# A change to a kernel

A Trainium2 kernel in Tile. Each change is traced through the code before it is run; then its result is given, and at the end why.

## The inputs

From the reference program:

~~~python
D_MODEL = 1024
BATCH = 1
SEQ = 1024
DEPTH = 1
DEC_BATCH = 8
DEC_SEQ = 16
PAST_LEN = 512
CHUNK = 64
EPS = 1e-6
SSD_HEADS = 16
SSD_HEAD_DIM = 64
D_SSM = SSD_HEADS * SSD_HEAD_DIM
SSD_GROUPS = 2
D_STATE = 128
CONV_W = 4
D_CONV = D_SSM + 2 * SSD_GROUPS * D_STATE
FOX_HEADS = 8
FOX_HEAD_DIM = 64
D_FOX = FOX_HEADS * FOX_HEAD_DIM
Q_BLOCK = 128
D_MIX = D_SSM + D_FOX
SPLIT_SIZES = (D_SSM, D_CONV, SSD_HEADS, D_FOX, D_FOX, D_FOX, FOX_HEADS)
D_IN_PROJ = sum(SPLIT_SIZES)
D_FF = 4 * D_MODEL
kernel_name = "hybrid_ssd_fox_streaming_step"
_first_inputs = setup_inputs
_narrow_inputs = setup_inputs
~~~

The reference program's inputs, by name, type and shape:

~~~text
x_prompt: float32 [1, 1024, 1024]
x_sample: float32 [8, 16, 1024]
cache_k: float32 [1, 8, 512, 8, 64]
cache_v: float32 [1, 8, 512, 8, 64]
cache_logf: float32 [1, 8, 512, 8]
state_ssm: float32 [1, 8, 16, 64, 128]
state_conv: float32 [1, 8, 3, 1536]
norm1_w: float32 [1, 1024]
w_in: float32 [1, 1024, 4120]
conv_w: float32 [1, 4, 1536]
conv_b: float32 [1, 1536]
dt_bias: float32 [1, 16]
A_log: float32 [1, 16]
D_skip: float32 [1, 16]
ssd_norm_w: float32 [1, 1024]
f_bias: float32 [1, 8]
q_norm_w: float32 [1, 64]
k_norm_w: float32 [1, 64]
w_out: float32 [1, 1536, 1024]
norm2_w: float32 [1, 1024]
w_up: float32 [1, 1024, 4096]
w_down: float32 [1, 4096, 1024]
~~~

## The kernel

This version passes the check below. Parts that the changes do not touch are left out, as marked.

~~~python
from contextlib import contextmanager
import concourse.bass as bass
import concourse.tile as tile
from concourse import mybir
F32 = mybir.dt.float32
F32R = mybir.dt.float32r
I32 = mybir.dt.int32
AF = mybir.ActivationFunctionType
ALU = mybir.AluOpType
AX = mybir.AxisListType
PSUM = bass.MemoryType.PSUM
DRAM = bass.MemoryType.DRAM
P = 128
D_MODEL = 1024
SEQ = 1024
NB = 8
TS = 16
PAST = 512
T = SEQ + NB * TS
NT = T // P
NTP = SEQ // P
TB = 384
NTB = T // TB
KD = D_MODEL // P
HS = 16
HF = 8
DF = 4096
EPS = 1e-6
NEG = -1e30
class Trunk:
    def __init__(self, nc, tc, I, O):
        self.nc, self.tc, self.I, self.O = nc, tc, I, O
        self.n = 0
    def pool(self, name, bufs=1, side="left", space=None):
        kw = dict(name=name, bufs=bufs, reuse_waits="tile")
        if space is not None:
            kw["space"] = space
        else:
            kw["side"] = side
        g = self.tc.tile_pool(**kw)
        return g
    def t(self, pool, shape, dt, tag, bufs=None):
        self.n += 1
        kw = {} if bufs is None else {"bufs": bufs}
        return pool.tile(shape, dt, tag=tag, name=f"{tag}_{self.n}", **kw)
    def psum(self, tag):
        return self.t(self.pp[tag], [P, 512], F32, tag)
    def small(self):
        i = self.iu
        self.iu = (i + 1) % (4 * len(self.pu))
        return self.pu[i % len(self.pu)][:, (i // len(self.pu)) * P:(i // len(self.pu) + 1) * P]
    @contextmanager
    def later(self, by=1000000):
        self.tc.cur_priority += by
        try:
            yield
        finally:
            self.tc.cur_priority -= by
    def rsqrt(self, pool, v, out, n):
        nc = self.nc
        ti = self.t(pool, [P, n], I32, "rs_i")
        y = self.t(pool, [P, n], F32, "rs_y")
        a = self.t(pool, [P, n], F32, "rs_a")
        xh = self.t(pool, [P, n], F32, "rs_x")
        nc.vector.tensor_scalar(ti, v.bitcast(I32), 1, None, op0=ALU.logical_shift_right)
        nc.vector.tensor_scalar(y.bitcast(I32), ti, -1.0, float(0x5F3759DF), op0=ALU.mult, op1=ALU.add)
        nc.vector.tensor_scalar(xh, v, -0.5, None, op0=ALU.mult)
        for it in range(3):
            nc.vector.tensor_tensor(a, y, y, op=ALU.mult)
            nc.vector.tensor_tensor(a, a, xh, op=ALU.mult)
            nc.vector.scalar_tensor_tensor(out if it == 2 else y, a, 1.5, y, op0=ALU.add, op1=ALU.mult)
    def split(self, src, n, raw_pool, pool, tag, bufs, lo="v"):
        nc = self.nc
        raw = self.t(raw_pool, [P, n], F32, "wraw")
        nc.sync.dma_start(raw, src)
        w = self.t(pool, [P, 2, n], F32R, tag, bufs)
        nc.scalar.activation(w[:, 0, :], raw, AF.Copy)
        eng = nc.vector if lo == "v" else nc.gpsimd
        eng.tensor_tensor(w[:, 1, :], raw, w[:, 0, :].bitcast(F32), op=ALU.subtract)
        return w
    def mm(self, out, lhsT, rhs, start, stop):
        self.nc.tensor.matmul(out, lhsT, rhs, start=start, stop=stop)
    def consts(self):
        nc, I = self.nc, self.I
        p = self.cp0
        c = self.c = {}
        ones = c["ones"] = self.t(p, [P, P], F32, "ones")
        nc.vector.memset(ones, 1.0)
        ident = c["ident"] = self.t(p, [P, P], F32, "ident")
        nc.gpsimd.affine_select(ident, ones, pattern=[[-1, P]], compare_op=ALU.is_equal,
                                fill=0.0, base=0, channel_multiplier=1)
        p = self.c2
        tri = c["tri"] = self.t(p, [P, P], F32, "tri")
        nc.gpsimd.affine_select(tri, ones, pattern=[[1, P]], compare_op=ALU.is_ge,
                                fill=0.0, base=0, channel_multiplier=-1)
        sl = c["sl"] = self.t(p, [P, P], F32, "sl")
        nc.gpsimd.affine_select(sl, ones, pattern=[[-1, P]], compare_op=ALU.is_gt,
                                fill=0.0, base=0, channel_multiplier=1)
        bon = c["bon"] = self.t(self.cp, [P, P], F32, "bon")
        nc.gpsimd.affine_select(bon, ones, pattern=[[-TS, NB], [0, TS]], compare_op=ALU.is_ge,
                                fill=0.0, base=0, channel_multiplier=1)
        nc.gpsimd.affine_select(bon, bon, pattern=[[TS, NB], [0, TS]], compare_op=ALU.is_ge,
                                fill=0.0, base=TS - 1, channel_multiplier=-1)
        btri = c["btri"] = self.t(p, [P, P], F32, "btri")
        nc.gpsimd.affine_select(btri, bon, pattern=[[1, P]], compare_op=ALU.is_ge,
                                fill=0.0, base=0, channel_multiplier=-1)
        self.w1 = self.t(self.c2, [P, KD], F32, "w1")
        nc.sync.dma_start(self.w1, I["n1w"])
    def load_x(self, tb, pr):
        nc, I = self.nc, self.I
        xh = self.t(self.xp, [P, 2, KD, TB], F32R, f"xh{tb}")
        self.xh.append(xh)
        for kp in range(KD // 2):
            x = self.t(pr, [P, 2, TB], F32, "x", 3)
            nc.sync.dma_start(x, I["xT"][tb, :, 2 * kp:2 * kp + 2, :])
            for j in range(2):
                k = 2 * kp + j
                nc.scalar.activation(xh[:, 0, k, :], x[:, j, :], AF.Copy, scale=self.w1[:, k:k + 1])
                nc.vector.scalar_tensor_tensor(xh[:, 1, k, :], x[:, j, :], self.w1[:, k:k + 1],
                                               xh[:, 0, k, :].bitcast(F32), op0=ALU.mult, op1=ALU.subtract)
            with self.later(300):
                nc.scalar.activation(x, x, AF.Square)
                if kp == 0:
                    acc = self.t(pr, [P, TB], F32, "sqacc", 1)
                    nc.vector.tensor_tensor(acc, x[:, 0, :], x[:, 1, :], op=ALU.add)
                else:
                    nc.vector.tensor_tensor(acc, acc, x[:, 0, :], op=ALU.add)
                    nc.vector.tensor_tensor(acc, acc, x[:, 1, :], op=ALU.add)
            yield
        ps = self.psum("t")
        for j in range(3):
            self.mm(ps[:, j:j + 1], acc[:, j * P:(j + 1) * P], self.c["ones"][:, 0:1], True, True)
        v = self.t(pr, [P, 3], F32, "ssum", 2)
        nc.vector.tensor_scalar(v, ps[:, 0:3], 1.0 / D_MODEL, EPS, op0=ALU.mult, op1=ALU.add)
# ... lines 135 to 138 left out
    def bcast_tok(self, pool, r, out):
        nc = self.nc
        ps = self.psum("t")
        for j in range(3):
            dg = self.t(pool, [P, P], F32, "diag", 2)
            nc.vector.tensor_scalar(dg, self.c["ident"], r[:, j:j + 1], None, op0=ALU.mult)
            self.mm(ps[:, j * P:(j + 1) * P], self.c["ones"], dg, True, True)
        nc.scalar.activation(out, ps[:, :TB], AF.Copy)
    def qkv(self):
        nc, I, O, c = self.nc, self.I, self.O, self.c
# ... lines 149 to 214 left out
                                nc.tensor.transpose(ps[:, j * P:(j + 1) * P], qkv[:, i0 + j, w * P:(w + 1) * P], c["ident"])
# ... lines 216 to 235 left out
                nc.tensor.transpose(ps[:, 0:P], qkv[:, NT - 1, 0:P], c["ident"])
                nc.tensor.transpose(ps[:, P:2 * P], qkv[:, NT - 1, P:2 * P], c["ident"])
# ... lines 238 to 240 left out
    def gates(self):
        nc, I, O, c = self.nc, self.I, self.O, self.c
        with self.pool("g1", 1) as p:
            N = NT * 24
# ... lines 245 to 269 left out
        nc, I, c = self.nc, self.I, self.c
        cp, dp = self.cp, self.dp
# ... lines 272 to 301 left out
            nc.tensor.transpose(pt[:, 0:P], fl(acs)[:, 0:128], c["ident"])
            nc.tensor.transpose(pt[0:HS, P:2 * P], fl(acs)[:, 128:144], c["ident"])
# ... lines 304 to 323 left out
            nc.tensor.transpose(pt[0:64, 0:P], fl(self.cF), c["ident"])
            nc.tensor.transpose(pt[0:HF, P:2 * P], cn, c["ident"])
# ... lines 326 to 346 left out
                nc.tensor.transpose(pt[0:64, j * P:(j + 1) * P], nk[:, j, :], c["ident"])
# ... lines 348 to 351 left out
        nc, I, O, c = self.nc, self.I, self.O, self.c
        dp = self.dp
        wp, wr, p = self.wp, self.wr, self.dtmp
        for cb in order:
# ... lines 356 to 414 left out
    def fox_prompt(self):
        nc, c = self.nc, self.c
        p = self.fsp
        if True:
            for g in range(4):
# ... lines 420 to 429 left out
                for i in range(NTP):
                    W = (i + 1) * P
# ... lines 432 to 437 left out
                    for h in range(2):
                        D = self.t(p, [P, SEQ], F32, "D", 5)
# ... lines 440 to 458 left out
                        else:
                            nc.scalar.activation(D[:, :W], D[:, :W], AF.Copy, scale=sl)
                        pt = self.t(p, [P, SEQ], F32, "pt", 3)
                        for a in range(np_):
                            lo, hi = a * 512, min(W, a * 512 + 512)
                            ps = self.psum("t")
                            for j in range(lo, hi, P):
                                nc.tensor.transpose(ps[:, j - lo:j - lo + P], D[:, j:j + P], c["ident"])
                            if h == 0:
                                nc.scalar.activation(pt[:, lo:hi], ps[:, :hi - lo], AF.Copy)
                            else:
                                nc.vector.tensor_copy(pt[:, lo:hi], ps[:, :hi - lo])
                        pts.append(pt)
                    o = (i % 4) * P
                    for j in range(i + 1):
                        for h in range(2):
                            self.mm(po[64 * h:64 * h + 64, o:o + P], v[:, j, 64 * h:64 * h + 64],
                                    pts[h][:, j * P:(j + 1) * P], j == 0, j == i)
                    if i % 4 == 3:
                        st = self.t(p, [P, 2, 512], F32R, "st", 1)
                        nc.scalar.activation(st[:, 0, :], po, AF.Copy)
                        nc.vector.tensor_tensor(st[:, 1, :], po, st[:, 0, :].bitcast(F32), op=ALU.subtract)
                        nc.sync.dma_start(self.mFd[g][:, :, (i - 3) * P:(i + 1) * P], st.bitcast(F32))
                    yield 0.7 * (i + 1)
    def fox_sample(self):
        nc, I, c = self.nc, self.I, self.c
        p = self.fsp
        if True:
            qb = self.t(p, [P, 4, NB, 32], F32, "qb", 1)
            nc.gpsimd.memset(qb, 0.0)
            q4 = self.qTs.rearrange("p g (b t) -> p g b t", t=TS)
            nc.vector.tensor_copy(qb[0:64, :, :, 0:TS], q4[0:64])
# ... lines 491 to 494 left out
            mk0 = self.t(p, [TS, TS], F32, "mk0", 1)
            nc.gpsimd.memset(mk0, 0.0)
            nc.gpsimd.affine_select(mk0, mk0, pattern=[[-1, TS]], compare_op=ALU.is_ge, fill=NEG, base=0, channel_multiplier=1)
            mkd = self.t(self.dp, [TS, TS], F32, "mkd")
            nc.sync.dma_start(mkd, mk0)
            for h in range(HF):
                sl = slice(h * TS, (h + 1) * TS)
                nc.sync.dma_start(cq[sl, :], self.cnTd[0, h].rearrange("(b t) -> t b", t=TS))
                nc.sync.dma_start(nbn[sl].rearrange("p b t -> p (b t)"), self.cnTd[1, h].partition_broadcast(TS))
                nc.sync.dma_start(mk[sl, :], mkd)
            psn = self.psum("s")
            for b in range(NB):
                for g in range(4):
                    self.mm(psn[32 * g:32 * g + 32, b * TS:(b + 1) * TS], qb[:, g, b, :],
                            self.kTs[:, g, b * TS:(b + 1) * TS], True, True)
            ln = self.t(p, [P, NB, TS], F32, "ln", 1)
            nc.vector.tensor_tensor(nbn, nbn, cq.unsqueeze(2).to_broadcast([P, NB, TS]), op=ALU.add)
# ... lines 512 to 514 left out
            for b in range(NB):
# ... lines 516 to 521 left out
                D = self.t(p, [P, PAST + P], F32, "D")
                for h in range(HF):
                    nc.sync.dma_start(D[h * TS:(h + 1) * TS, 0:PAST], self.nckTd[b * HF + h].partition_broadcast(TS))
                nc.gpsimd.memset(D[:, PAST:], 0.0)
                ps = self.psum("s")
                for g in range(4):
                    self.mm(ps[32 * g:32 * g + 32, :], qb[:, g, b, :], kt[g], True, True)
                sm = self.t(p, [P, 8], F32, "sm")
                nc.vector.tensor_scalar(D[:, 0:PAST], D[:, 0:PAST], cq[:, b:b + 1], None, op0=ALU.add)
                nc.vector.tensor_tensor_reduce(D[:, 0:PAST], ps, D[:, 0:PAST], 1.0, -3.4e38,
                                               op0=ALU.add, op1=ALU.max, accum_out=sm[:, 0:1])
                nc.vector.tensor_reduce(sm[:, 1:2], ln[:, b, :], axis=AX.X, op=ALU.max)
                nc.vector.tensor_reduce(sm[:, 2:3], sm[:, 0:2], axis=AX.X, op=ALU.max, negate=True)
                nc.scalar.activation(D[:, 0:PAST], D[:, 0:PAST], AF.Exp, bias=sm[:, 2:3], accum_out=sm[:, 3:4])
                dn = D[:, PAST + b * TS:PAST + (b + 1) * TS]
                nc.scalar.activation(dn, ln[:, b, :], AF.Exp, bias=sm[:, 2:3], accum_out=sm[:, 4:5])
                nc.vector.tensor_tensor(sm[:, 5:6], sm[:, 3:4], sm[:, 4:5], op=ALU.add)
                nc.vector.reciprocal(sm[:, 5:6], sm[:, 5:6])
                nc.vector.tensor_scalar(D, D, sm[:, 5:6], None, op0=ALU.mult)
                pt = self.t(p, [P, 5, P], F32, "pt")
                ps = self.psum("t")
                for j in range(4):
                    nc.tensor.transpose(ps[:, j * P:(j + 1) * P], D[:, j * P:(j + 1) * P], c["ident"])
                nc.scalar.activation(pt[:, 0:4, :].rearrange("p a b -> p (a b)"), ps, AF.Copy)
                ps = self.small()
                nc.tensor.transpose(ps, D[:, PAST:], c["ident"])
                nc.vector.tensor_copy(pt[:, 4, :], ps)
                po = self.small()
                for j in range(5):
                    for g in range(4):
                        rhs = v[j][:, g * P:(g + 1) * P] if j < 4 else self.vs[:, g, :]
                        self.mm(po[32 * g:32 * g + 32, :], pt[:, j, 32 * g:32 * g + 32], rhs, j == 0, j == 4)
                ot = self.t(p, [P, P], F32, "ot")
                nc.vector.tensor_copy(ot, po)
                ps = self.small()
                nc.tensor.transpose(ps, ot, c["ident"])
                p4 = ps.rearrange("p (g x) -> p g x", x=32)
                nc.vector.tensor_copy(oS[0:64, :, b * TS:(b + 1) * TS], p4[0:64, :, 0:TS])
                nc.vector.tensor_copy(oS[64:128, :, b * TS:(b + 1) * TS], p4[64:128, :, TS:32])
                yield 3.4
            for g in range(4):
                st = self.t(p, [P, 2, P], F32R, "st", 2)
                nc.scalar.activation(st[:, 0], oS[:, g], AF.Copy)
                nc.vector.tensor_tensor(st[:, 1], oS[:, g], st[:, 0].bitcast(F32), op=ALU.subtract)
                nc.sync.dma_start(self.mFd[g][:, :, SEQ:T], st.bitcast(F32))
            yield 0.1
    def ssd_load(self, g, ch, sx, nb):
        nc, p = self.nc, self.sp
        acsT = self.acsTd.rearrange("(c h) t -> c h t", h=HS)
        M = self.t(p, [P, 8, P], F32, "M", 3)
        nc.sync.dma_start(M, acsT[ch, 8 * g:8 * g + 8, :].partition_broadcast(P))
        bt = self.t(p, [P, P], F32, "bt", 3)
        nc.sync.dma_start(bt, self.bcD[g][ch])
        ct = self.t(p, [P, P], F32, "ct" + sx, nb)
        nc.sync.dma_start(ct, self.bcD[2 + g][ch])
        x = self.t(p, [P, 4, P], F32, "x", 3)
        nc.sync.dma_start(x, self.xD[g][ch].rearrange("b p t -> p b t"))
        E = self.t(p, [P, 4, P], F32, "E" + sx, nb)
        a2 = acsT[ch, 8 * g:8 * g + 8, :].rearrange("(j e) t -> e j t", e=2)
        for e in range(2):
            nc.sync.dma_start(E[64 * e:64 * e + 64], a2[e].partition_broadcast(64))
        return M, bt, ct, x, E
    def ssd_diag(self, g, ch, sx, nb):
        nc, c, p = self.nc, self.c, self.sp
        smp = ch == NTP
        M, bt, ct, x, E = self.ssd_load(g, ch, sx, nb)
        nc.gpsimd.affine_select(M, M, pattern=[[0, 8], [1, P]], compare_op=ALU.is_ge, fill=NEG, base=0, channel_multiplier=-1)
        if smp:
            M4 = M.rearrange("p h (b t) -> p h b t", t=TS)
            nc.gpsimd.affine_select(M4, M4, pattern=[[0, 8], [-TS, NB], [0, TS]], compare_op=ALU.is_ge, fill=NEG,
                                    base=0, channel_multiplier=1)
        for h in range(8):
            nc.scalar.activation(M[:, h, :], M[:, h, :], AF.Exp, bias=self.nacs[:, ch, 8 * g + h:8 * g + h + 1])
        nc.scalar.activation(E, E, AF.Exp)
        ps = self.small()
        self.mm(ps, bt, ct, True, True)
        cb = self.t(p, [P, P], F32, "cb", 2)
        nc.scalar.activation(cb, ps, AF.Copy)
        ps = self.small()
        nc.tensor.transpose(ps, bt, c["ident"])
        bk = self.t(p, [P, P], F32, "bk" + sx, nb)
        nc.scalar.activation(bk, ps, AF.Copy)
        nc.vector.tensor_tensor(M, M, cb.unsqueeze(1).to_broadcast([P, 8, P]), op=ALU.mult)
        ps = self.psum("t")
        for j in range(4):
            nc.tensor.transpose(ps[:, j * P:(j + 1) * P], x[:, j, :], c["ident"])
        xd = self.t(p, [P, 8, 64], F32, "xd", 2)
        nc.vector.tensor_tensor(xd, ps.rearrange("p (h d) -> p h d", d=64),
                                self.dt[:, ch, 8 * g:8 * g + 8].unsqueeze(2).to_broadcast([P, 8, 64]), op=ALU.mult)
        xt = self.t(p, [P, 8, 64], F32, "xt" + sx, nb)
        nc.gpsimd.tensor_tensor(xt, xd, self.tail[:, ch, 8 * g:8 * g + 8].unsqueeze(2).to_broadcast([P, 8, 64]), op=ALU.mult)
        pd = self.psum("o")
        for j in range(4):
            for e in range(2):
                h = 2 * j + e
                self.mm(pd[64 * e:64 * e + 64, j * P:(j + 1) * P], xd[:, h, :], M[:, h, :], True, True)
        y = self.t(p, [P, 4, P], F32, "y" + sx, 1 if smp else 3)
        pd4 = pd.rearrange("p (a b) -> p a b", b=P)
        for j in range(4):
            nc.vector.scalar_tensor_tensor(y[:, j, :], x[:, j, :], self.dsk[:, 4 * g + j:4 * g + j + 1], pd4[:, j, :],
                                           op0=ALU.mult, op1=ALU.add)
        return y, ct, E, bk, xt.rearrange("p h d -> p (h d)")
    def ssd(self, g, ch, st):
        nc, O, p = self.nc, self.O, self.sp
        y, ct, E, bk, xt = self.ssd_diag(g, ch, "", 2)
        if ch > 0:
            po = self.psum("s")
            for j in range(4):
                self.mm(po[:, j * P:(j + 1) * P], st[0][:, j * P:(j + 1) * P], ct, True, True)
            nc.vector.tensor_tensor(E, po.rearrange("p (a b) -> p a b", b=P), E, op=ALU.mult)
            nc.vector.tensor_tensor(y, y, E, op=ALU.add)
        pn = self.psum("t")
        self.mm(pn, bk, xt, True, True)
        sn = self.t(p, [P, 512], F32, f"st{g}", 2)
        if ch == 0:
            nc.vector.tensor_copy(sn, pn)
        else:
            nc.gpsimd.tensor_tensor(sn.rearrange("p (h d) -> p h d", d=64), st[0].rearrange("p (h d) -> p h d", d=64),
                                    self.dec[:, ch, 8 * g:8 * g + 8].unsqueeze(2).to_broadcast([P, 8, 64]), op=ALU.mult)
            nc.vector.tensor_tensor(sn, pn, sn, op=ALU.add)
        st[0] = sn
        if ch == NTP - 1:
            nc.sync.dma_start(O["pssm"][:, g * 512:(g + 1) * 512], sn)
        return y
    def ssd_sample(self):
        nc, I, O, c, p = self.nc, self.I, self.O, self.c, self.sp
        gs = []
        for g in range(2):
            gs.append(self.ssd_diag(g, NTP, f"s{g}", 1))
            yield
        self.ysmp = [a[0] for a in gs]
        for b in range(NB):
            ts = slice(b * TS, (b + 1) * TS)
            for g in range(2):
                y, ct, E, bk, xt = gs[g]
                sb = self.t(p, [P, 512], F32, "sb", 2)
                nc.sync.dma_start(sb, I["ssT"][b, :, g * 512:(g + 1) * 512])
                po = self.small()
                for j in range(4):
                    self.mm(po[:, j * TS:(j + 1) * TS], sb[:, j * P:(j + 1) * P], ct[:, ts], True, True)
                nc.vector.tensor_tensor(E[:, :, ts], po[:, 0:4 * TS].rearrange("p (a b) -> p a b", b=TS), E[:, :, ts], op=ALU.mult)
                nc.vector.tensor_tensor(y[:, :, ts], y[:, :, ts], E[:, :, ts], op=ALU.add)
                bkb = self.t(p, [P, P], F32, "bkb", 2)
                nc.gpsimd.tensor_scalar(bkb, bk, c["bon"][:, b * TS:b * TS + 1], 1.0, op0=ALU.mult, op1=ALU.mult)
                pn = self.psum("t")
                self.mm(pn, bkb, xt, True, True)
                s8 = sb.rearrange("p (h d) -> p h d", d=64)
                nc.gpsimd.tensor_tensor(s8, s8, self.decs[:, b, 8 * g:8 * g + 8].unsqueeze(2).to_broadcast([P, 8, 64]), op=ALU.mult)
                nc.vector.tensor_tensor(sb, pn, sb, op=ALU.add)
                nc.scalar.dma_start(O["sssm"][b, :, g * 512:(g + 1) * 512], sb)
                yield
    def mix_ssd(self, ch, ys):
        nc = self.nc
        p = self.mtp
        tb, o = ch // 3, (ch % 3) * P
        if o == 0:
            self.mx.append([self.t(self.mxp, [P, 2, 4, TB], F32R, "mx", 3) for g in range(2)])
        sqs = []
        for g in range(2):
            y = ys[g]
            z = self.t(p, [P, 4, P], F32, "z", 2)
            nc.sync.dma_start(z, self.zD[g][ch].rearrange("j p t -> p j t"))
            nc.vector.tensor_tensor(y, y, z, op=ALU.mult)
            nc.scalar.activation(z, y, AF.Square)
            sqs.append(self.t(p, [P, P], F32, "sq", 2))
            nc.vector.tensor_reduce(sqs[g], z.rearrange("p j t -> p t j"), axis=AX.X, op=ALU.add)
        ps = self.small()
        for g in range(2):
            self.mm(ps[:, g:g + 1], sqs[g], self.c["ones"][:, 0:1], True, True)
        v = self.t(p, [P, 2], F32, "v", 2)
        rv = self.t(p, [P, 2], F32, "rv", 2)
        nc.vector.tensor_scalar(v, ps[:, 0:2], 0.25 / 512, EPS, op0=ALU.mult, op1=ALU.add)
        self.rsqrt(p, v, rv, 2)
        for g in range(2):
            ps = self.small()
            y, mx = ys[g], self.mx[tb][g]
            dg = self.t(p, [P, P], F32, "diag", 1)
            nc.vector.tensor_scalar(dg, self.c["ident"], rv[:, g:g + 1], None, op0=ALU.mult)
            self.mm(ps, self.c["ones"], dg, True, True)
            for j in range(4):
                nc.vector.scalar_tensor_tensor(y[:, j, :], y[:, j, :], self.snw[:, 4 * g + j:4 * g + j + 1],
                                               ps, op0=ALU.mult, op1=ALU.mult)
            nc.scalar.activation(mx[:, 0, :, o:o + P], y, AF.Copy)
            nc.vector.tensor_tensor(mx[:, 1, :, o:o + P], y, mx[:, 0, :, o:o + P].bitcast(F32), op=ALU.subtract)
    def out_fox(self, tb):
        nc = self.nc
        p = self.fop
        mx = []
        for k in range(4):
            mx.append(self.t(p, [P, 2, TB], F32R, "mf", 4))
            nc.sync.dma_start(mx[k].bitcast(F32), self.mFd[k][:, :, tb * TB:(tb + 1) * TB])
        for m in range(KD):
            w = self.split(self.I["wof"][m], 512, self.wr3, self.wp3, "w", 4, "g")
            xx = self.t(p, [P, TB], F32, "xx", 2)
            nc.sync.dma_start(xx, self.I["xT"][tb, :, m, :])
            ps = self.psum("d")
            for k in range(4):
                o = k * P
                self.mm(ps[:, :TB], w[:, 0, o:o + P], mx[k][:, 0, :], k == 0, False)
                self.mm(ps[:, :TB], w[:, 0, o:o + P], mx[k][:, 1, :], False, False)
                self.mm(ps[:, :TB], w[:, 1, o:o + P], mx[k][:, 0, :], False, k == 3)
            nc.vector.tensor_tensor(xx, ps[:, :TB], xx, op=ALU.add)
            nc.scalar.dma_start(self.x2d[tb][:, m, :], xx)
    def out_ssd(self, tb):
        nc = self.nc
        nc.sync.dma_start(self.x2[tb], self.x2d[tb])
        for m in range(KD):
            ws = [self.split(self.I["wos"][m, :, i * 512:(i + 1) * 512], 512, self.wr3, self.wp3, "w", 4, "g")
                  for i in range(2)]
            ps = self.psum("d")
            for k in range(8):
                w, o = ws[k // 4], (k % 4) * P
# ... lines 734 to 740 left out
    def norm2_block(self, tb, m):
# ... lines 742 to 744 left out
        w = self.w2[:, m:m + 1]
        nc.scalar.activation(xw[:, 0, m, :], x, AF.Copy, scale=w)
        nc.vector.scalar_tensor_tensor(xw[:, 1, m, :], x, w, xw[:, 0, m, :].bitcast(F32), op0=ALU.mult, op1=ALU.subtract)
        if m == 0:
            nc.scalar.activation(acc, x, AF.Square)
        else:
            sq = self.t(p, [P, TB], F32, "n2s", 1)
            nc.scalar.activation(sq, x, AF.Square)
            nc.vector.tensor_tensor(acc, acc, sq, op=ALU.add)
        if m == KD - 1:
            ps = self.psum("t")
            for j in range(3):
                self.mm(ps[:, j:j + 1], acc[:, j * P:(j + 1) * P], self.c["ones"][:, 0:1], True, True)
            v = self.t(p, [P, 3], F32, "n2v", 2)
            rv = self.t(p, [P, 3], F32, "n2r", 2)
# ... lines 760 to 762 left out
    def mlp(self):
        nc, I, O = self.nc, self.I, self.O
        NG = DF // 512
        wp, wr = self.wp3, self.wr3
        with self.pool("mh", 6) as hp, self.pool("mt", 2) as p:
            hid = {}
            def up(f):
                ws = [self.split(I["wu"][f, :, i * 512:(i + 1) * 512], 512, wr, wp, "w", 4) for i in range(2)]
                h = hid[f] = self.t(hp, [P, 2, T], F32R, "h")
                for tb in range(NTB):
                    ps = self.psum("d")
                    xw = self.xw[tb]
                    for k in range(KD):
# ... lines 776 to 783 left out
                    nc.vector.scalar_tensor_tensor(r, r, 0.0, r, op0=ALU.max, op1=ALU.mult)
                    nc.scalar.activation(h[:, 0, ts], r, AF.Copy)
                    nc.gpsimd.tensor_tensor(h[:, 1, ts], r, h[:, 0, ts].bitcast(F32), op=ALU.subtract)
            def down(g):
                for m in range(KD):
                    w = self.split(I["wd"][g, :, m * 512:(m + 1) * 512], 512, wr, wp, "w", 4)
                    for tb in range(NTB):
                        ts = slice(tb * TB, (tb + 1) * TB)
                        ps = self.psum("s")
                        for k in range(4):
                            o = k * P
# ... lines 795 to 806 left out
            for g in range(NG):
# ... lines 808 to 811 left out
                if g + 1 < NG:
                    up(4 * g + 6)
                    up(4 * g + 7)
    def weave(self, dense, chain):
        for _ in chain:
            pass
        with self.later():
            for _ in dense:
                pass
    def build(self):
        nc, tc, I, O = self.nc, self.tc, self.I, self.O
        from contextlib import ExitStack
        from itertools import chain
        with ExitStack() as es:
            self.cp0 = es.enter_context(self.pool("const0"))
            c1 = ExitStack()
            self.cp = cp = c1.enter_context(self.pool("const1", 1, "right"))
            self.dp = dp = es.enter_context(self.tc.tile_pool(name="dram", bufs=1, space=DRAM))
            pb = es.enter_context(self.pool("psb", 2, space=PSUM))
            s12 = ExitStack()
            pc = s12.enter_context(self.pool("psc", 2, space=PSUM))
            self.pp = {"d": pb, "t": pb, "s": pc, "o": pc}
            ld = lambda pl, nm, shape, src: (lambda t: (nc.sync.dma_start(t, src), t)[1])(self.t(pl, shape, F32, nm))
            self.rstd1 = self.t(cp, [P, NT], F32, "rstd1")
            self.dt = self.t(cp, [P, NT, HS], F32, "dt")
            self.lf = self.t(cp, [P, NT, HF], F32, "lf")
            self.acs = self.t(cp, [P, NT, HS], F32, "acs")
            self.nacs = self.t(cp, [P, NT, HS], F32, "nacs")
            self.tail = self.t(cp, [P, NT, HS], F32, "tail")
            self.dec = self.t(cp, [P, NTP, HS], F32, "dec")
            self.decs = self.t(cp, [P, NB, HS], F32, "decs")
            self.cF = self.t(cp, [P, NTP, HF], F32, "cF")
            self.dsk = ld(cp, "dsk", [P, 8], I["dsk"])
            self.snw = ld(cp, "snw", [P, 8], I["snw"])
            nc.vector.tensor_scalar(self.snw, self.snw, 0.5, None, op0=ALU.mult)
            self.w2 = self.t(self.cp0, [P, KD], F32, "w2")
            nc.sync.dma_start(self.w2, I["n2w"])
            self.qTs = self.t(cp, [P, 4, P], F32, "qTs")
            self.kTs = self.t(cp, [P, 4, P], F32, "kTs")
            self.vs = self.t(cp, [P, 4, P], F32, "vs")
            self.xD = [self.t(dp, [NT, 4, P, P], F32, f"xD{g}") for g in range(2)]
            self.zD = [self.t(dp, [NT, 4, P, P], F32, f"zD{g}") for g in range(2)]
            self.bcD = [self.t(dp, [NT, P, P], F32, f"bcD{g}") for g in range(4)]
            self.x2d = [self.t(dp, [P, KD, TB], F32, f"x2d{tb}") for tb in range(NTB)]
            self.mFd = [self.t(dp, [P, 2, T], F32, f"mFd{g}") for g in range(4)]
            xs = ExitStack()
            self.xp = xs.enter_context(self.pool("xh", 1, "right"))
            self.r1b = self.t(self.xp, [P, T], F32, "r1b")
            self.c2 = self.xp
            self.consts()
            self.dtf = self.t(self.c2, [P, NT, 24], F32, "dtf")
            self.bias24 = self.t(self.c2, [P, 24], F32, "bias24")
            nc.sync.dma_start(self.bias24, I["bias24"].partition_broadcast(P))
            self.qkv()
            self.scans()
            ws = ExitStack()
            self.wp = ws.enter_context(self.pool("wc", 4, "right"))
            self.wr = ws.enter_context(self.pool("wcr", 3, "right"))
            self.dz = ws.enter_context(self.pool("dz", 1, "right"))
            with self.pool("dx", 1, "right") as self.dtmp, self.pool("fx", 2) as self.fsp:
                self.cwh = ld(self.dtmp, "cwh", [P, 12, 4], I["cw"])
                self.cbh = ld(self.dtmp, "cbh", [P, 12], I["cb"])
                self.cprev = ld(self.dtmp, "cprev", [P, 12, NB, 3], I["sconv"])
                nc.vector.tensor_scalar(self.cwh, self.cwh, 0.5, None, op0=ALU.mult)
                nc.vector.tensor_scalar(self.cbh, self.cbh, 0.5, None, op0=ALU.mult)
                self.pcv = self.t(self.dtmp, [P, 12, 3], F32, "pcv")
                self.scv = self.t(self.dtmp, [P, 12, NB, 3], F32, "scv")
                self.weave(self.dense_in([16, 17, 18, 19] + list(range(8, 16))), self.fox_prompt())
                nc.sync.dma_start(O["pconv"], self.pcv)
                nc.sync.dma_start(O["sconv_o"], self.scv)
            s12.close()
            s3 = ExitStack()
            pc = s3.enter_context(self.pool("ps1", 1, space=PSUM))
            self.pp = {"d": pb, "t": pb, "s": pc, "o": pc}
            self.pu, self.iu = [self.t(pc, [P, 512], F32, f"u{i}") for i in range(2)], 0
            x2s, p3 = ExitStack(), ExitStack()
            self.wp3 = x2s.enter_context(self.pool("w", 4))
            self.wr3 = x2s.enter_context(self.pool("wr", 3))
            self.fop = p3.enter_context(self.pool("fo", 2))
            self.fsp = p3.enter_context(self.pool("fs", 2))
            with self.later():
                for _ in self.dense_in(range(8)):
                    pass
            ws.close()
            xs.close()
            ws = ExitStack()
            self.mxp = ws.enter_context(self.pool("mx", 1, "right"))
            self.sp = p3.enter_context(self.pool("ssd", 2))
            self.mtp = p3.enter_context(self.pool("mt", 1))
            self.mx = []
            fs, smp = self.fox_sample(), self.ssd_sample()
            st = [[None], [None]]
            for ch in range(NTP):
                next(fs, None)
                next(fs, None)
                ys = [self.ssd(g, ch, st[g]) for g in range(2)]
                self.mix_ssd(ch, ys)
                for _ in range(3):
                    next(smp, None)
                if ch == NTP - 2:
                    for _ in chain(fs, smp):
                        pass
                    self.mix_ssd(NTP, self.ysmp)
            with self.later():
                for tb in range(NTB):
                    self.out_fox(tb)
            p3.close()
            x2p = x2s.enter_context(self.pool("x2", 1))
            self.n2p = x2p
            self.n2a = [self.t(x2p, [P, TB], F32, f"n2a{tb}") for tb in range(NTB)]
            self.x2 = [self.t(x2p, [P, KD, TB], F32, f"x2{tb}") for tb in range(NTB)]
            xwp = x2s.enter_context(self.pool("xw", 1))
            self.xw = [self.t(xwp, [P, 2, KD, TB], F32R, f"xw{tb}") for tb in range(NTB)]
            self.r2b = self.t(xwp, [P, T], F32, "r2b")
            with self.later():
                for tb in range(NTB):
                    self.out_ssd(tb)
            ws.close()
            c1.close()
            s3.close()
            with self.pool("psm", 2, space=PSUM) as pc:
                self.pp = {"d": pb, "s": pc}
                self.mlp()
            x2s.close()
def layout(inp):
    import numpy as np
# ... lines 938 to 942 left out
    oz, oc, od, oq, ok, ov, of = 0, 1024, 2560, 2576, 3088, 3600, 4112
    gs = []
    for i in range(4):
# ... lines 946 to 948 left out
        m = np.concatenate(cols, 1)
        gs.append(m.reshape(KD, P, -1).transpose(1, 0, 2).reshape(P, -1))
    a["wq0"] = gs[0]
    a["wq"] = np.stack(gs[1:])
    ch = w[:, :2560].reshape(KD, P, 20, P).transpose(2, 1, 0, 3)
    a["wch"] = ch.reshape(20, P, KD * P)
    a["n1w"] = g["norm1_w"][0].reshape(KD, P).T
    a["qkw"] = np.stack([g["q_norm_w"][0], g["k_norm_w"][0]])
# ... lines 957 to 962 left out
    a["alog"] = g["A_log"][0]
    a["clf"] = g["cache_logf"][0].reshape(NB, 4, P, HF).transpose(2, 1, 0, 3).reshape(P, 4, NB * HF)
    a["ckT"] = g["cache_k"][0].reshape(NB, PAST, 4, P).transpose(0, 3, 2, 1)
    a["cv"] = g["cache_v"][0].reshape(NB, 4, P, 512).transpose(0, 2, 1, 3)
    a["ssT"] = g["state_ssm"][0].reshape(NB, 1024, P).transpose(0, 2, 1)
    a["sconv"] = g["state_conv"][0].reshape(NB, 3, 12, P).transpose(3, 2, 0, 1)
    a["cw"] = g["conv_w"][0].reshape(4, 12, P).transpose(2, 1, 0)
    a["cb"] = g["conv_b"][0].reshape(12, P).T
    a["dsk"] = np.repeat(g["D_skip"][0], 64).reshape(8, P).T
    a["snw"] = g["ssd_norm_w"][0].reshape(8, P).T
    a["bias24"] = np.concatenate([g["dt_bias"][0], g["f_bias"][0]])
    return {k: np.ascontiguousarray(v) for k, v in a.items()}
OUTS = {"yT": (D_MODEL, T), "kx": (NT, P, 512), "vx": (NT, P, 512), "lf": (P, NT, HF), "pssm": (P, 1024),
        "sssm": (NB, P, 1024), "pconv": (P, 12, 3), "sconv_o": (P, 12, NB, 3)}
def kernel(**inputs):
# ... lines 978 to 982 left out
    I = {k: nc.dram_tensor("in_" + k, v.shape, mybir.dt.from_np(v.dtype), kind="ExternalInput").ap()
         for k, v in arrays.items()}
    O = {k: nc.dram_tensor("out_" + k, s, F32, kind="ExternalOutput").ap() for k, s in OUTS.items()}
    with tile.TileContext(nc, schedule_with_timeline_sim=True) as tc:
        Trunk(nc, tc, I, O).build()
    res = _run(nc, [{"in_" + k: v for k, v in arrays.items()}], core_ids=[0]).results[0]
    r = {k: res["out_" + k] for k in OUTS}
    y = r["yT"].T
    k = r["kx"].reshape(T, HF, 64)
    v = r["vx"].reshape(T, HF, 64)
    lf = r["lf"].transpose(1, 0, 2).reshape(T, HF)
    c = np.ascontiguousarray
    return (c(y[:SEQ]).reshape(1, SEQ, D_MODEL), c(y[SEQ:]).reshape(NB, TS, D_MODEL),
            c(k[:SEQ]).reshape(1, 1, SEQ, HF, 64), c(v[:SEQ]).reshape(1, 1, SEQ, HF, 64),
            c(lf[:SEQ]).reshape(1, 1, SEQ, HF),
            c(r["pssm"].T).reshape(1, 1, HS, 64, P),
            c(r["pconv"].transpose(2, 1, 0)).reshape(1, 1, 3, 12 * P),
            c(k[SEQ:]).reshape(1, NB, TS, HF, 64), c(v[SEQ:]).reshape(1, NB, TS, HF, 64),
            c(lf[SEQ:]).reshape(1, NB, TS, HF),
            c(r["sssm"].transpose(0, 2, 1)).reshape(1, NB, HS, 64, P),
            c(r["sconv_o"].transpose(2, 3, 1, 0)).reshape(1, NB, 3, 12 * P))
~~~

## The check

Each version is built for the chip and then run in the instruction-level simulator with its race detector on. The run must end, and the outputs must be finite and agree with the reference within bounds. A version can fail by a data race, a semaphore race, a deadlock, NaN or inf, wrong values, a read of memory that it has not written, or a refusal by the build. The simulator fills memory that was never written with NaN and refuses most reads of bytes that still belong to an earlier tile. Tile gives a tile its slot at its first write; tiles of one tag take their slots in the order in which the code first writes them, while other ready work may be reordered; a deadlock over slots is found when the kernel is built.

## Change 1, to the kernel above

~~~diff
--- before.py
+++ after.py
@@ -45,10 +45,6 @@
         return pool.tile(shape, dt, tag=tag, name=f"{tag}_{self.n}", **kw)
     def psum(self, tag):
         return self.t(self.pp[tag], [P, 512], F32, tag)
-    def small(self):
-        i = self.iu
-        self.iu = (i + 1) % (4 * len(self.pu))
-        return self.pu[i % len(self.pu)][:, (i // len(self.pu)) * P:(i // len(self.pu) + 1) * P]
     @contextmanager
     def later(self, by=1000000):
         self.tc.cur_priority += by
@@ -543,17 +539,17 @@
                 for j in range(4):
                     nc.tensor.transpose(ps[:, j * P:(j + 1) * P], D[:, j * P:(j + 1) * P], c["ident"])
                 nc.scalar.activation(pt[:, 0:4, :].rearrange("p a b -> p (a b)"), ps, AF.Copy)
-                ps = self.small()
+                ps = self.psum("c")[:, 0:P]
                 nc.tensor.transpose(ps, D[:, PAST:], c["ident"])
                 nc.vector.tensor_copy(pt[:, 4, :], ps)
-                po = self.small()
+                po = self.psum("m")[:, 0:P]
                 for j in range(5):
                     for g in range(4):
                         rhs = v[j][:, g * P:(g + 1) * P] if j < 4 else self.vs[:, g, :]
                         self.mm(po[32 * g:32 * g + 32, :], pt[:, j, 32 * g:32 * g + 32], rhs, j == 0, j == 4)
                 ot = self.t(p, [P, P], F32, "ot")
                 nc.vector.tensor_copy(ot, po)
-                ps = self.small()
+                ps = self.psum("c")[:, 0:P]
                 nc.tensor.transpose(ps, ot, c["ident"])
                 p4 = ps.rearrange("p (g x) -> p g x", x=32)
                 nc.vector.tensor_copy(oS[0:64, :, b * TS:(b + 1) * TS], p4[0:64, :, 0:TS])
@@ -593,14 +589,13 @@
         for h in range(8):
             nc.scalar.activation(M[:, h, :], M[:, h, :], AF.Exp, bias=self.nacs[:, ch, 8 * g + h:8 * g + h + 1])
         nc.scalar.activation(E, E, AF.Exp)
-        ps = self.small()
-        self.mm(ps, bt, ct, True, True)
+        ps = self.psum("c")
+        self.mm(ps[:, 0:P], bt, ct, True, True)
+        nc.tensor.transpose(ps[:, P:2 * P], bt, c["ident"])
         cb = self.t(p, [P, P], F32, "cb", 2)
-        nc.scalar.activation(cb, ps, AF.Copy)
-        ps = self.small()
-        nc.tensor.transpose(ps, bt, c["ident"])
+        nc.scalar.activation(cb, ps[:, 0:P], AF.Copy)
         bk = self.t(p, [P, P], F32, "bk" + sx, nb)
-        nc.scalar.activation(bk, ps, AF.Copy)
+        nc.scalar.activation(bk, ps[:, P:2 * P], AF.Copy)
         nc.vector.tensor_tensor(M, M, cb.unsqueeze(1).to_broadcast([P, 8, P]), op=ALU.mult)
         ps = self.psum("t")
         for j in range(4):
@@ -615,7 +610,7 @@
             for e in range(2):
                 h = 2 * j + e
                 self.mm(pd[64 * e:64 * e + 64, j * P:(j + 1) * P], xd[:, h, :], M[:, h, :], True, True)
-        y = self.t(p, [P, 4, P], F32, "y" + sx, 1 if smp else 3)
+        y = self.t(p, [P, 4, P], F32, "y" + sx, 1 if smp else 4)
         pd4 = pd.rearrange("p (a b) -> p a b", b=P)
         for j in range(4):
             nc.vector.scalar_tensor_tensor(y[:, j, :], x[:, j, :], self.dsk[:, 4 * g + j:4 * g + j + 1], pd4[:, j, :],
@@ -654,9 +649,9 @@
             ts = slice(b * TS, (b + 1) * TS)
             for g in range(2):
                 y, ct, E, bk, xt = gs[g]
-                sb = self.t(p, [P, 512], F32, "sb", 2)
+                sb = self.t(p, [P, 512], F32, "sb", 3)
                 nc.sync.dma_start(sb, I["ssT"][b, :, g * 512:(g + 1) * 512])
-                po = self.small()
+                po = self.psum("m")
                 for j in range(4):
                     self.mm(po[:, j * TS:(j + 1) * TS], sb[:, j * P:(j + 1) * P], ct[:, ts], True, True)
                 nc.vector.tensor_tensor(E[:, :, ts], po[:, 0:4 * TS].rearrange("p (a b) -> p a b", b=TS), E[:, :, ts], op=ALU.mult)
@@ -667,7 +662,9 @@
                 self.mm(pn, bkb, xt, True, True)
                 s8 = sb.rearrange("p (h d) -> p h d", d=64)
                 nc.gpsimd.tensor_tensor(s8, s8, self.decs[:, b, 8 * g:8 * g + 8].unsqueeze(2).to_broadcast([P, 8, 64]), op=ALU.mult)
-                nc.vector.tensor_tensor(sb, pn, sb, op=ALU.add)
+                pe = self.t(p, [P, 512], F32, "pe", 2)
+                nc.scalar.activation(pe, pn, AF.Copy)
+                nc.gpsimd.tensor_tensor(sb, sb, pe, op=ALU.add)
                 nc.scalar.dma_start(O["sssm"][b, :, g * 512:(g + 1) * 512], sb)
                 yield
     def mix_ssd(self, ch, ys):
@@ -685,15 +682,16 @@
             nc.scalar.activation(z, y, AF.Square)
             sqs.append(self.t(p, [P, P], F32, "sq", 2))
             nc.vector.tensor_reduce(sqs[g], z.rearrange("p j t -> p t j"), axis=AX.X, op=ALU.add)
-        ps = self.small()
+        ps = self.psum("m")
         for g in range(2):
             self.mm(ps[:, g:g + 1], sqs[g], self.c["ones"][:, 0:1], True, True)
         v = self.t(p, [P, 2], F32, "v", 2)
         rv = self.t(p, [P, 2], F32, "rv", 2)
         nc.vector.tensor_scalar(v, ps[:, 0:2], 0.25 / 512, EPS, op0=ALU.mult, op1=ALU.add)
         self.rsqrt(p, v, rv, 2)
+        ps2 = self.psum("m")
         for g in range(2):
-            ps = self.small()
+            ps = ps2[:, g * P:(g + 1) * P]
             y, mx = ys[g], self.mx[tb][g]
             dg = self.t(p, [P, P], F32, "diag", 1)
             nc.vector.tensor_scalar(dg, self.c["ident"], rv[:, g:g + 1], None, op0=ALU.mult)
@@ -834,13 +832,10 @@
             ld = lambda pl, nm, shape, src: (lambda t: (nc.sync.dma_start(t, src), t)[1])(self.t(pl, shape, F32, nm))
             self.rstd1 = self.t(cp, [P, NT], F32, "rstd1")
             self.dt = self.t(cp, [P, NT, HS], F32, "dt")
-            self.lf = self.t(cp, [P, NT, HF], F32, "lf")
-            self.acs = self.t(cp, [P, NT, HS], F32, "acs")
             self.nacs = self.t(cp, [P, NT, HS], F32, "nacs")
             self.tail = self.t(cp, [P, NT, HS], F32, "tail")
             self.dec = self.t(cp, [P, NTP, HS], F32, "dec")
             self.decs = self.t(cp, [P, NB, HS], F32, "decs")
-            self.cF = self.t(cp, [P, NTP, HF], F32, "cF")
             self.dsk = ld(cp, "dsk", [P, 8], I["dsk"])
             self.snw = ld(cp, "snw", [P, 8], I["snw"])
             nc.vector.tensor_scalar(self.snw, self.snw, 0.5, None, op0=ALU.mult)
@@ -858,6 +853,9 @@
             self.xp = xs.enter_context(self.pool("xh", 1, "right"))
             self.r1b = self.t(self.xp, [P, T], F32, "r1b")
             self.c2 = self.xp
+            self.cF = self.t(self.xp, [P, NTP, HF], F32, "cF")
+            self.lf = self.t(self.xp, [P, NT, HF], F32, "lf")
+            self.acs = self.t(self.xp, [P, NT, HS], F32, "acs")
             self.consts()
             self.dtf = self.t(self.c2, [P, NT, 24], F32, "dtf")
             self.bias24 = self.t(self.c2, [P, 24], F32, "bias24")
@@ -882,11 +880,10 @@
             s12.close()
             s3 = ExitStack()
             pc = s3.enter_context(self.pool("ps1", 1, space=PSUM))
-            self.pp = {"d": pb, "t": pb, "s": pc, "o": pc}
-            self.pu, self.iu = [self.t(pc, [P, 512], F32, f"u{i}") for i in range(2)], 0
+            self.pp = {"d": pb, "t": pb, "s": pc, "o": pc, "c": pc, "m": pc}
             x2s, p3 = ExitStack(), ExitStack()
             self.wp3 = x2s.enter_context(self.pool("w", 4))
-            self.wr3 = x2s.enter_context(self.pool("wr", 3))
+            self.wr3 = x2s.enter_context(self.pool("wr", 2))
             self.fop = p3.enter_context(self.pool("fo", 2))
             self.fsp = p3.enter_context(self.pool("fs", 2))
             with self.later():
@@ -901,17 +898,18 @@
             self.mx = []
             fs, smp = self.fox_sample(), self.ssd_sample()
             st = [[None], [None]]
+            prev = None
             for ch in range(NTP):
+                ys = [self.ssd(g, ch, st[g]) for g in range(2)]
                 next(fs, None)
                 next(fs, None)
-                ys = [self.ssd(g, ch, st[g]) for g in range(2)]
-                self.mix_ssd(ch, ys)
+                if prev:
+                    self.mix_ssd(*prev)
+                prev = ch, ys
                 for _ in range(3):
                     next(smp, None)
-                if ch == NTP - 2:
-                    for _ in chain(fs, smp):
-                        pass
-                    self.mix_ssd(NTP, self.ysmp)
+            self.mix_ssd(NTP, self.ysmp)
+            self.mix_ssd(*prev)
             with self.later():
                 for tb in range(NTB):
                     self.out_fox(tb)
~~~

### Trace

1. The diff, in order.
   - `small()`, which handed out quarter-bank slices of `u0`/`u1`, is removed.
   - `fox_sample`: three slices become `psum("c")`, `psum("m")`, `psum("c")`, each `[:, 0:P]`.
   - `ssd_diag`: one "c" tile takes the `bt`/`ct` matmul in columns 0:128 and the transpose in 128:256. Tag `y` goes from 3 to 4 buffers.
   - `ssd_sample`: `sb` 2 to 3, `po` on "m", new SBUF tile `pe`, final add moved from VectorE to GpSimd.
   - `mix_ssd`: two "m" tiles, `ps` and `ps2`.
   - `build`: `lf`, `acs`, `cF` move from `const1` to `xh`; `pp` gains "c" and "m"; `wr` 3 to 2; the loop runs `mix_ssd` one chunk late.

2. PSUM count. `psb` has 2 buffers for "d" and "t": 4 banks. `ps1` has 1 buffer for "s", "o", "c", "m": 4 banks. That is 8 of 8; `u0` and `u1` are gone. `psm` opens after `s3.close()`, so it gets the four banks back and uses two for "s".

3. Are all users of `small()` replaced? The printed calls in `fox_sample`, `ssd_diag`, `ssd_sample` and `mix_ssd` all are. In the first phase `dense_in` runs before `self.pu` ever existed, so that body cannot have depended on it there. The left-out lines of `norm2_block` and `out_ssd` are unseen. The new names are put into `self.pp` before any of the four functions is called.

4. Contents of the "c" bank in `ssd_diag`. Both PE writes precede both ScalarE reads: `cb` reads `ps[:, 0:P]`, `bk` reads `ps[:, P:2 * P]`. Does the second write harm the first? The Trainium skill's PSUM page says a first matmul clears written-bits over the bank, not data, and neither write accumulates later. Columns 256:512 are never read.

5. Accumulation in fox `po`. The j loop, 0 to 4, accumulates with four g interleaved in one bank, at partitions 0, 32, 64, 96. Each g is its own quadrant, so the four starts at j == 0 do not clear one another. The bank has no other tile until `ot` has copied it. This closes more tightly than the former shared bank.

6. Single-buffer tags "c" and "m": can one be live when the next is first written? In fox, "c" is copied to `pt` before the second "c"; "m" is copied to `ot`. In `ssd_sample`, `po` is read into `E` before the yield. In `mix_ssd`, `ps` is read into `v` before `ps2` is written. No "c" or "m" tile crosses a yield, so code order always frees the slot.
   `ps2` is written for g = 0, read by the VectorE loop, then written for g = 1 in other columns. Tile's bank tracking orders PE against VectorE there.

7. The new state add. `pe` is written by ScalarE from `pn`; GpSimd reads `sb` and `pe`, both SBUF, so no GpSimd operand is in PSUM. The preceding GpSimd multiply writes `s8`, a view of `sb`, on the same partitions. `sb` is still read by the `po` matmuls before that multiply, a write-after-read that Tile tracks. The scalar-queue DMA follows the add as a tracked read. Three `sb` and two `pe` buffers each live for one trip.

8. Generators. `fox_sample` yields eight times in the b loop and once at the end. Two steps per chunk: ch 0 does b 0 and 1, ch 3 does b 6 and 7, and the first step of ch 4 writes the `st` tail into `mFd`. `ssd_sample` yields 2 + 16 = 18 times; three per chunk finishes it at ch 5. Dropping `chain(fs, smp)` therefore loses no work. `self.ysmp` is set on the third step, at ch 0.

9. The late mix. At ch = 1 `mix_ssd(0)` runs, at ch = 4 `mix_ssd(3)`, at ch = 7 `mix_ssd(6)`; then chunks 8 and 7. `self.mx` is appended at 0, 3, 6, so `mx[2]` exists for chunk 8 (offset 256) and chunk 7 (offset 128).
   `y` holds two tiles of ch - 1 and two of ch: exactly 4. `ssd(2)` needs the tiles of chunk 0, whose `mix_ssd` stands earlier in the code, at ch 1.

10. Does the tag "mx" close a cycle? It has 3 slots and 6 tiles: t0, t1 for block 0, t2, t3 for block 1, t4, t5 for block 2. t3, first written in `mix_ssd(3)` with g = 1, needs t0 released, and t0's reader `out_ssd(0)` stands later in the code. What does `out_ssd(0)` need?
    - The `w` and "d" order puts all `out_fox` before it, and `out_fox(2)` reads `mFd` columns 768 to 1151, hence all of `fox_sample`. In the new order the last fox step at ch 4 precedes `mix_ssd(3)`, so fox's "c", "m", "t", "s" tiles are not queued behind the blocked instruction.
    - Block 0 of `mx` needs `mix_ssd(2)`, which is earlier.
    - `x2[0]` reuses bytes freed by `p3`. `n2a` takes 4.5 KiB, so `x2[0]` lies at 4.5 to 16.5 KiB. `fo` is 12 + 3 = 15 KiB and `fs` follows, so it overlaps those two, both finished by then.

11. What does the blocked mix hold? In `mix_ssd(3)` with g = 1, the `ps` reads into `y` precede the write to `mx`, so the "m" bank is released; only `y` is kept. `out_ssd(0)` uses none of `y`, "m", "c". t4 follows t1, freed by the same `out_ssd(0)`. t5, in `mix_ssd(6)`, needs `out_ssd(1)`, which needs `mix_ssd(5)`, earlier again. `x2[1]` at 16.5 to 28.5 KiB falls in `fs`, whose printed tiles `qb`, `D`, `pt` alone give about 14 KiB. The cycle does not form from printed lines; `out_ssd`'s tail is left out.

12. The moved constants. `cF`, `lf`, `acs` are created in `xh` before `qkv()` and `scans()`, so writers and readers use the same names. `xh` closes after the second `dense_in`. Afterwards the printed code reads `nacs`, `dt`, `tail`, `dec`, `decs` in SBUF and `acsTd`, `cnTd`, `nckTd` in DRAM; none is a moved tile. Left-out lines of `fox_sample` are not visible.

13. Space. `sp` grows 2 + 2 + 4 = 8 KiB; `wr` gives back 2 KiB and the moves 288 + 576 + 256 = 1120 bytes. Net growth is near 5 KiB. The full total needs the unseen `kt` and `v` tiles, so it cannot be formed. In the first phase the moved bytes stay between two open right-hand pools, so nothing grows. With `wr` at 2, each raw tile dies inside `split`, so two slots cannot deadlock.

14. Weighing. No printed line gives a race, an unwritten read or wrong numbers. Remaining risks are the SBUF total and a slot cycle through "mx". The riskiest new ordering is `mix_ssd(3)` against the one-bank tags, closed by `next(fs, None)` standing before `self.mix_ssd(*prev)`. The forecast is that the version passes.

Verdict before the run: it passes the check (chance of passing: 80 in 100).

### Result

The version passed the check.

## Why change 1 passed

A near version deadlocked:

~~~text
DeadlockException: Deadlock detected!
Tile D_1114_6975 (needed by I-6984, InstMemset from kernel.py::525) is waiting for a slot of tag 'D' of pool 'fs' (bufs=2); all of that tag's slots are held by D_1035_6599, D_1049_6674.
Tile cv_1047_6668 (needed by I-6672, InstDMACopy from kernel.py::521) is waiting for a slot of tag 'cv' of pool 'fs' (bufs=6); all of that tag's slots are held by cv_1031_6591, cv_1032_6592, cv_1033_6593, cv_1034_6594, cv_1045_6666, cv_1046_6667.
[cut]
~~~

From that version to this one (the hunks that bear on the fault; 5 others are left out):

~~~diff
--- before.py
+++ after.py
@@ -46,8 +46,4 @@
     def psum(self, tag):
         return self.t(self.pp[tag], [P, 512], F32, tag)
-    def small(self, use):
-        L = self.pu[use]
-        L.append(L.pop(0))
-        return L[-1]
     @contextmanager
     def later(self, by=1000000):
@@ -544,8 +540,8 @@
                     nc.tensor.transpose(ps[:, j * P:(j + 1) * P], D[:, j * P:(j + 1) * P], c["ident"])
                 nc.scalar.activation(pt[:, 0:4, :].rearrange("p a b -> p (a b)"), ps, AF.Copy)
-                ps = self.small("fs")
+                ps = self.psum("c")[:, 0:P]
                 nc.tensor.transpose(ps, D[:, PAST:], c["ident"])
                 nc.vector.tensor_copy(pt[:, 4, :], ps)
-                po = self.small("fs")
+                po = self.psum("m")[:, 0:P]
                 for j in range(5):
                     for g in range(4):
@@ -554,5 +550,5 @@
                 ot = self.t(p, [P, P], F32, "ot")
                 nc.vector.tensor_copy(ot, po)
-                ps = self.small("fs")
+                ps = self.psum("c")[:, 0:P]
                 nc.tensor.transpose(ps, ot, c["ident"])
                 p4 = ps.rearrange("p (g x) -> p g x", x=32)
@@ -594,12 +590,11 @@
             nc.scalar.activation(M[:, h, :], M[:, h, :], AF.Exp, bias=self.nacs[:, ch, 8 * g + h:8 * g + h + 1])
         nc.scalar.activation(E, E, AF.Exp)
-        ps = self.small("cb")
-        self.mm(ps, bt, ct, True, True)
+        ps = self.psum("c")
+        self.mm(ps[:, 0:P], bt, ct, True, True)
+        nc.tensor.transpose(ps[:, P:2 * P], bt, c["ident"])
         cb = self.t(p, [P, P], F32, "cb", 2)
-        nc.scalar.activation(cb, ps, AF.Copy)
-        ps = self.small("cb")
-        nc.tensor.transpose(ps, bt, c["ident"])
+        nc.scalar.activation(cb, ps[:, 0:P], AF.Copy)
         bk = self.t(p, [P, P], F32, "bk" + sx, nb)
-        nc.scalar.activation(bk, ps, AF.Copy)
+        nc.scalar.activation(bk, ps[:, P:2 * P], AF.Copy)
         nc.vector.tensor_tensor(M, M, cb.unsqueeze(1).to_broadcast([P, 8, P]), op=ALU.mult)
         ps = self.psum("t")
@@ -655,7 +650,7 @@
             for g in range(2):
                 y, ct, E, bk, xt = gs[g]
-                sb = self.t(p, [P, 512], F32, "sb", 2)
+                sb = self.t(p, [P, 512], F32, "sb", 3)
                 nc.sync.dma_start(sb, I["ssT"][b, :, g * 512:(g + 1) * 512])
-                po = self.small("smp")
+                po = self.psum("m")
                 for j in range(4):
                     self.mm(po[:, j * TS:(j + 1) * TS], sb[:, j * P:(j + 1) * P], ct[:, ts], True, True)
@@ -686,5 +683,5 @@
             sqs.append(self.t(p, [P, P], F32, "sq", 2))
             nc.vector.tensor_reduce(sqs[g], z.rearrange("p j t -> p t j"), axis=AX.X, op=ALU.add)
-        ps = self.small("mix")
+        ps = self.psum("m")
         for g in range(2):
             self.mm(ps[:, g:g + 1], sqs[g], self.c["ones"][:, 0:1], True, True)
@@ -693,6 +690,7 @@
         nc.vector.tensor_scalar(v, ps[:, 0:2], 0.25 / 512, EPS, op0=ALU.mult, op1=ALU.add)
         self.rsqrt(p, v, rv, 2)
+        ps2 = self.psum("m")
         for g in range(2):
-            ps = self.small("mix")
+            ps = ps2[:, g * P:(g + 1) * P]
             y, mx = ys[g], self.mx[tb][g]
             dg = self.t(p, [P, P], F32, "diag", 1)
@@ -883,10 +881,8 @@
             s3 = ExitStack()
             pc = s3.enter_context(self.pool("ps1", 1, space=PSUM))
-            self.pp = {"d": pb, "t": pb, "s": pc, "o": pc}
-            pu = [self.t(pc, [P, 512], F32, f"u{i}")[:, j * P:(j + 1) * P] for i in range(2) for j in range(4)]
-            self.pu = {"cb": pu[0:4], "mix": pu[4:6], "fs": pu[6:7], "smp": pu[7:8]}
+            self.pp = {"d": pb, "t": pb, "s": pc, "o": pc, "c": pc, "m": pc}
             x2s, p3 = ExitStack(), ExitStack()
             self.wp3 = x2s.enter_context(self.pool("w", 4))
-            self.wr3 = x2s.enter_context(self.pool("wr", 3))
+            self.wr3 = x2s.enter_context(self.pool("wr", 2))
             self.fop = p3.enter_context(self.pool("fo", 2))
             self.fsp = p3.enter_context(self.pool("fs", 2))
~~~

The easiest break is the small PSUM space: a tile kept across chunks can hold a slot that the next work needs. Here `ps = self.psum("c")` and `self.psum("m")` make a fresh tile per use, read out before the next write of that tag, so one buffer suffices.

In the near version `pu = [self.t(...)[...] for i in range(2) for j in range(4)]` calls `self.t` eight times: four tiles of tag `u0` and four of `u1`, in a pool with one buffer. The rotation returns to each `cb` tile in later chunks, so the first holds the slot of `u0` and the second never gets one. Likely chain, since the message is cut: in `ssd` of chunk 0 the `bk` transpose stalls, so `pn` of tag "t" is never written, and the later "t" tiles queue behind it, those of `fox_sample` among them. Its `D` and `cv` tiles then stay held, as printed. By name count `D_1035`, `D_1049` and `D_1114` are likely b = 2, 3 and 4.

The rule is given with the check: a slot is assigned at first write, in code order per tag. The passing original called `self.t` once per `u{i}` and sliced afterwards.

On a chip. No chip run of this version is shown, and a pass in the simulator leaves that open.

The trace in hindsight. Step 6 decided it: no "c" or "m" tile outlives its block, so the single slots come free in code order. Step 2 gave the matching eight banks. The count in step 9, four `y` tiles for two chunks, holds, as do the 18 sample steps of step 8. Steps 3, 11, 12 and 13 rested partly on left-out lines. The result settles, for this build, the SBUF total, the reads of moved constants and the possible cycle through "mx".

To carry over. When PSUM scratch space is regrouped, count how many times the tile call is evaluated per tag against the pool's buffers, comprehensions included, and, where a tag has one buffer, check that each tile's last use precedes the next tile's first write.
